# Modulated gated-convolution and state-space layer with input and output projections

A Trainium2 kernel in Tile, and a series of changes to it. Each change is traced through the code, then its result is given.

`phase_project` multiplies the modulated tokens by `w_in` in two passes of 1024 and 1088 tokens, taking 256 columns of weights per entry of `work`. Each operand is split into a high and a low F32R part. Groups 0 and 1 use plain block products, the loop over `range(2, last)` runs seven products per group from sums and differences of blocks, and `last_pair` finishes with block products that it sums in the banks. PE accumulates in eight single-slot PSUM banks, ACT and DVE split weights and empty banks, convolution work is queued with `push`, and gate and state work is hooked to (group, slot) pairs, with row tiles `row0` to `row7` passed from one user to the next. Results spill to DRAM, and `phase_mix` reads them back for the scan and the output projection; order comes from tracked tile accesses and from single slots per tag.

## The inputs

The reference program's inputs, by name, type and shape:

~~~text
x_prompt: float32 [1, 2048, 1024]
x_sample: float32 [1, 64, 1024]
state_conv_a: float32 [1, 1, 2, 1024]
state_conv_b: float32 [1, 1, 3, 2048]
state_ssm: float32 [1, 1, 16, 64, 128]
c_prompt: float32 [1, 1024]
c_sample: float32 [1, 1024]
w_mod: float32 [1, 1024, 3072]
b_mod: float32 [1, 3072]
norm_in_w: float32 [1, 1024]
w_in: float32 [1, 1024, 7184]
conv_a_w: float32 [1, 3, 1024]
norm_a_w: float32 [1, 1024]
conv_b_w: float32 [1, 4, 2048]
conv_b_b: float32 [1, 2048]
dt_bias: float32 [1, 16]
a_log: float32 [1, 16]
d_skip: float32 [1, 16]
norm_b_w: float32 [1, 1024]
w_out: float32 [1, 2048, 1024]
norm_f_w: float32 [1024]
~~~

## The kernel

This version passes the check below. Parts that the changes do not touch are left out, as marked.

~~~python
from collections import deque
from contextlib import ExitStack
import concourse.bass as bass
import concourse.tile as tile
from concourse import mybir
from concourse._compat import with_exitstack
F32 = mybir.dt.float32
F32R = mybir.dt.float32r
AF = mybir.ActivationFunctionType
ALU = mybir.AluOpType
D = 1024
NP_TOK = 2048
NS_TOK = 64
NTOK = NP_TOK + NS_TOK
KT = D // 128
NCH = 17
NH = 16
EPS = 1e-5
PASS = ((0, 512, ((0, 512),)), (1024, 544, ((0, 272), (272, 272))))
PRODS = ("A11", "S1", "S2", "S4", "S3", "A12", "A22")
COL_B, COL_C, COL_H, COL_G, COL_Z, COL_X, COL_DT = 0, 1024, 2048, 3072, 4096, 5120, 7168
@with_exitstack
# ... lines 23 to 29 left out
):
    nc = tc.nc
    PE, ACT, DVE, POOL, SP = nc.tensor, nc.scalar, nc.vector, nc.gpsimd, nc.sync
# ... lines 33 to 35 left out
    def tile_rows(ap):
        return ap.rearrange("k (t p) -> (k t) p", p=128)
    def pool(stack, name, bufs=1, **kw):
        return stack.enter_context(tc.tile_pool(name=name, bufs=bufs, **kw))
    dram = pool(ctx, "dram", space=bass.MemoryType.DRAM)
    xb_d = dram.tile([NCH, 128, 2, 8, 128], F32, tag="xb_d", name="xb_d")
    z_d = dram.tile([NCH, 128, 8, 128], F32, tag="z_d", name="z_d")
    va_d = dram.tile([NCH, 128, 8, 128], F32, tag="va_d", name="va_d")
    r_d = dram.tile([NCH * NH, 128], F32, tag="r_d", name="r_d")
    g_d = dram.tile([2, D], F32, tag="g_d", name="g_d")
    vb_d = dram.tile([128, 8, NS_TOK], F32, tag="vb_d", name="vb_d")
    s0_d = dram.tile([128, D], F32, tag="s0_d", name="s0_d")
    hs_d = dram.tile([128, KT, 1088], F32, tag="hs_d", name="hs_d")
    const = pool(ctx, "const")
    cst = const.tile([128, 256], F32, tag="cst", name="cst")
    ident, umask = cst[:, 0:128], cst[:, 128:256]
    ones = const.tile([128, 128], F32, tag="ones", name="ones")
    par = const.tile([128, 128], F32, tag="par", name="par")
    ini = const.tile([128, 80], F32, tag="ini", name="ini")
    stash = const.tile([128, 128], F32, tag="stash", name="stash")
    scol = const.tile([128, KT, 2], F32, tag="scol", name="scol")
    bcol = const.tile([128, KT, 2], F32, tag="bcol", name="bcol")
    cvec = const.tile([128, 2, KT], F32, tag="cvec", name="cvec")
    dcol = const.tile([128, 8], F32, tag="dcol", name="dcol")
    dt_t = const.tile([128, NCH, NH], F32, tag="dt_t", name="dt_t")
    acum = const.tile([128, NCH, NH], F32, tag="acum", name="acum")
    dend = const.tile([128, NCH, NH], F32, tag="dend", name="dend")
    cdec = const.tile([128, NCH, NH], F32, tag="cdec", name="cdec")
    rbs = const.tile([128, 1], F32, tag="rbs", name="rbs")
    mhalf = const.tile([128, 1], F32, tag="mhalf", name="mhalf")
    stats = pool(ctx, "stats", bufs=4)
    def ca_w(k, t):
        return par[:, k * 8 + t:k * 8 + t + 1]
    def na_w(t):
        return par[:, 24 + t:25 + t]
    def cb_w(k, t):
        return par[:, 32 + k * 16 + t:33 + k * 16 + t]
    def cb_b(t):
        return par[:, 96 + t:97 + t]
    def nb_w(t):
        return par[:, 112 + t:113 + t]
    def rsqrt_mean(ss, n, out):
        ms = stats.tile([128, 1], F32, tag="ms", name="ms")
        DVE.tensor_scalar(out=ms[:n], in0=ss, scalar1=1.0 / D, scalar2=EPS, op0=ALU.mult, op1=ALU.add)
        POOL.tensor_tensor(out=out, in0=ms[:n], in1=mhalf[:n], op=ALU.pow)
    wo = {}
    def phase_project():
        stack = ExitStack()
        psum = pool(stack, "ps1", bufs=1, space=bass.MemoryType.PSUM, reuse_waits="tile")
        hstack = ExitStack()
        ring = [4, 5, 6, 7]
        def bank(no=None):
            if no is None:
                no = ring.pop(0)
                ring.append(no)
            return psum.tile([128, 512], F32, tag=f"bank{no}", name=f"bank{no}")
        for no in range(8):
# ... lines 93 to 95 left out
        carry_b = lp.tile([128, 16, 3], F32, tag="carry_b", name="carry_b")
        carry_a = lp.tile([128, 8, 2], F32, tag="carry_a", name="carry_a")
        wdt = lp.tile([128, 12, 48], F32R, tag="wdt", name="wdt")
        bg, later, now = deque(), deque(), [0]
        def push(cost, fn, tags=(), ready=0):
            bg.append((ready, cost, frozenset(tags), fn))
        def after(fn, tags=(), wait=1):
            later.append((now[0] + wait, frozenset(tags), fn))
# ... lines 104 to 117 left out
            def mine(tags):
                return tag is None or tag in tags
# ... lines 120 to 128 left out
        def row(i, shape, name, dtype=F32):
            flush(i)
            return (hs1 if 2 <= i <= 5 else lp).tile(shape, dtype, tag=f"row{i}", name=name)
        hq = {}
        def h_tile(q, half):
            hq[q] = [home[q].tile([128, 4, half], F32R, tag=f"{kind}{q}", name=f"{kind}{q}") for kind in ("hi", "lo")]
            return hq[q]
        def split(src, hi, lo):
            ACT.copy(out=hi, in_=src)
            DVE.tensor_tensor(out=lo, in0=src, in1=hi.bitcast(F32), op=ALU.subtract)
# ... lines 139 to 144 left out
        raws = [hs1.tile([128, KT, 256], F32, tag=f"raw{i}", name=f"raw{i}") for i in range(2)]
# ... lines 146 to 153 left out
        def x_sums(xs, ss, i0=0, i1=4):
            for i, (off, n, t) in list(enumerate(xs))[i0:i1]:
                for h in range(2):
                    junk = lp.tile([128, 544], F32, tag="junk", name="junk")
                    ACT.activation(out=junk[:n, 0:512], in_=t[:n, h * 512:(h + 1) * 512], func=AF.Square,
                                   accum_out=ss[:n, i, h:h + 1])
        def x_ss():
            return stats.tile([128, 4, 2], F32, tag="ss", name="ss", bufs=2)
        def x_scale(xs, ss):
            w, n = len(xs), xs[0][1]
            ms = stats.tile([128, 4], F32, tag="ms4", name="ms4", bufs=2)
# ... lines 165 to 174 left out
        SRC = ((0, 0), (0, 1), (0, 0), (1, 1), None, (1, 0), (1, 0))
        wstate = {}
        def w_load(g):
            if g >= len(work):
                return
            raw = raws[g % 2] = hs1.tile([128, KT, 256], F32, tag=f"raw{g % 2}", name="raw")
            col = work[g][0]
            SP.dma_start(out=raw, in_=w_in[:, col:col + 256].rearrange("(k p) f -> p k f", p=128))
            wstate[g] = {"raw": raw, "w": {}}
        def quarter(raw, i, j):
            return raw[:, 4 * i:4 * i + 4, 128 * j:128 * j + 128]
        def sub(out, a, b):
            DVE.tensor_tensor(out=out, in0=a, in1=b, op=ALU.subtract)
        def w_src(g, j):
            st = wstate[g]
            return st["t3"] if SRC[j] is None else quarter(st["raw"], *SRC[j])
        def w_hi(g, j):
            w = lp.tile([128, 2, 4, 128], F32R, tag=f"w{j}", name=f"w{j}")
            wstate[g]["w"][j] = w
            ACT.copy(out=w[:, 0], in_=w_src(g, j))
        def w_lo(g, j):
            w = wstate[g]["w"][j]
            sub(w[:, 1], w_src(g, j), w[:, 0].bitcast(F32))
            st = wstate[g]
            raw = st["raw"]
            b11, b12, b21, b22 = (quarter(raw, *ij) for ij in ((0, 0), (0, 1), (1, 0), (1, 1)))
            if j == 0:
                st["t3"] = lp.tile([128, 4, 128], F32, tag="t3", name="t3")
                sub(st["t3"], b22, b12)
                sub(b12, b12, b11)
            elif j == 1:
                sub(b11, b22, b12)
            elif j == 5:
                sub(b21, b21, b11)
        W_COST = (2.1, 1.4, 0.7, 0.7, 0.7, 1.4, 0.7)
# ... lines 210 to 235 left out
        def evac(p, g, s):
            half = PASS[p][1]
            kind = work[g][1]
            if s < 3:
                keep[s] = lp.tile([128, 544], F32, tag=f"keep{s}", name=f"keep{s}")
# ... lines 241 to 258 left out
        def z_pair(t0):
            kind = {"base": 0, "gap": 0}
            def begin(p):
                kind["rows"] = [row(f, [128, 1088], "z_row") for f in range(2)]
            def done(p, f):
                t, n, r = t0 + f, 2 * PASS[p][1], kind["rows"][f]
                def dst(c0, c1, m):
                    return z_d[c0:c1, :, t, 0:m].rearrange("c p t -> p c t")
                def fin():
                    ACT.activation(out=r[:, 0:n], in_=r[:, 0:n], func=AF.Silu)
                    spill(dst, r, p, 0)
                after(fin, (f,))
            kind.update(begin=begin, done=done)
            return COL_Z + t0 * 128, kind
        def x_pair(t0):
            kind = {"base": 3, "gap": 3}
            def begin(p):
                kind["rows"] = []
                for f in range(2):
                    r, t = row(2 + f, [128, 1094], "raw_row"), t0 + f
                    kind["rows"].append(r)
                    if p == 0:
                        POOL.memset(r[:, 0:3], 0.0)
                    else:
                        POOL.tensor_copy(out=r[:, 0:3], in_=carry_b[:, t, :])
                        POOL.tensor_copy(out=r[:, 1027:1030], in_=ini[:, 16:64].rearrange("p (s t) -> p s t", t=16)[:, :, t])
            def done(p, f):
                t, r = t0 + f, kind["rows"][f]
                n = 1091 if p else 1024
                if t < 8:
                    half, slot = t // 4, t % 4
                else:
                    g = (t - 8) % 4
                    half, slot = g // 2, (4 if t < 12 else 6) + g % 2
                def dst(c0, c1, m):
                    return xb_d[c0:c1, :, half, slot, 0:m].rearrange("c p t -> p c t")
                held = {}
                tags = (2 + f, 4 + f)
                def first():
                    held["acc"] = row(4 + f, [128, 1094], "acc")
                    DVE.tensor_scalar(out=held["acc"][:, 0:n], in0=r[:, 0:n], scalar1=cb_w(0, t), scalar2=None, op0=ALU.mult)
                    if p == 0:
                        POOL.tensor_copy(out=carry_b[:, t, :], in_=r[:, 1024:1027])
                    else:
                        st = stash[:, 0:96].rearrange("p (q s t) -> p q s t", q=2, s=3)
                        POOL.tensor_copy(out=st[:, 0, :, t], in_=r[:, 1024:1027])
                        POOL.tensor_copy(out=st[:, 1, :, t], in_=r[:, 1091:1094])
                    for k in (3, 2, 1):
                        bg.appendleft((0, 1.3, frozenset(tags), lambda k=k: tap(k)))
                def tap(k):
                    acc = held["acc"]
                    DVE.scalar_tensor_tensor(out=acc[:, 0:n], in0=r[:, k:k + n], scalar=cb_w(k, t),
                                             in1=acc[:, 0:n], op0=ALU.mult, op1=ALU.add)
                    if k == 3:
                        after(fin, (4 + f,))
                def fin():
                    acc = held["acc"]
                    ACT.activation(out=acc[:, 0:n], in_=acc[:, 0:n], func=AF.Silu, bias=cb_b(t), scale=1.0)
                    spill(dst, acc, p, 3)
                push(0.7, first, (2 + f,))
            kind.update(begin=begin, done=done)
            return COL_X + t0 * 128, kind
        def a_pairs(t0):
            held = {}
            def c_begin(p):
                kc["rows"] = held["c"] = [row(f, [128, 1094], "c_row") for f in range(2)]
# ... lines 325 to 334 left out
            def h_done(p, f):
# ... lines 336 to 354 left out
                for k, cost in ((0, 0.7), (1, 1.3), (2, 1.3)):
                    push(cost, lambda k=k: tap(k), (f, 6 + f))
            def gb_begin(kind, name):
                def begin(p):
# ... lines 359 to 363 left out
            def times(p, f, r):
                c, n = held["c"][f], 1090 if p else 1024
                DVE.tensor_tensor(out=c[:, 0:n], in0=c[:, 0:n], in1=r[:, 0:n], op=ALU.mult)
            def g_done(p, f):
                r, n = kg["rows"][f], 1090 if p else 1024
                def fin():
                    ACT.activation(out=r[:, 0:n], in_=r[:, 0:n], func=AF.Silu)
                    push(1.3, lambda: times(p, f, r), (f, 6 + f), now[0])
                after(fin, (f, 6 + f))
            def dst(f):
                def at(c0, c1, m):
                    return va_d[c0:c1, :, t0 + f, 0:m].rearrange("c p t -> p c t")
                return at
            def b_done(p, f):
                r, c = kb["rows"][f], held["c"][f]
                def fin():
                    times(p, f, r)
                    after(lambda: spill(dst(f), c, p, 2), (f,))
                push(1.3, fin, (f, 6 + f))
            def b_last(f):
# ... lines 384 to 391 left out
                def store():
                    SP.dma_start(out=dst(f)(8, 16, 128), in_=c[:, 0:1024].rearrange("p (c t) -> p c t", t=128))
                return part, store
            kc = {"base": 0, "gap": 2, "begin": c_begin, "done": lambda p, f: None}
            kh = {"base": 2, "gap": 2, "begin": h_begin, "done": h_done}
            kg = {"base": 0, "gap": 2, "done": g_done}
# ... lines 398 to 401 left out
        def dt_parts():
            held = {}
            nn = NCH * NH
            def flat(t):
                return t.rearrange("p c h -> p (c h)")
            def load():
                held["raw"] = raw = lp.tile([128, 12, NH], F32, tag="dt_raw", name="dt_raw")
                SP.dma_start(out=raw[:, 0:8, :], in_=w_in[:, COL_DT:COL_DT + NH].rearrange("(k p) f -> p k f", p=128))
                POOL.memset(wdt[:, :, 32:48].bitcast(F32), 0.0)
                held["bias"] = stats.tile([128, NH], F32, tag="dtb", name="dtb", bufs=1)
                held["av"] = stats.tile([128, NH], F32, tag="alog", name="alog", bufs=1)
# ... lines 413 to 446 left out
            def softplus(r):
# ... lines 448 to 454 left out
                def one():
                    DVE.tensor_scalar(out=q, in0=e, scalar1=2.0, scalar2=None, op0=ALU.add)
                    DVE.reciprocal(out=q, in_=q)
# ... lines 458 to 461 left out
                def term(m):
                    DVE.tensor_tensor(out=sr, in0=sr, in1=q, op=ALU.mult)
                    DVE.tensor_scalar(out=sr, in0=sr, scalar1=2.0 / m, scalar2=None, op0=ALU.add)
# ... lines 465 to 472 left out
                for m in (11, 9, 7, 5, 3, 1):
                    push(0.7, lambda m=m: term(m), (r,))
                push(1.6, end, (r,))
            def decays(r):
# ... lines 477 to 495 left out
        gate_held = {}
        def gate_load(k, r):
            raw = row(r, [128, D], "raw_gate")
            SP.dma_start(out=raw, in_=w_mod.rearrange("(p k) n -> p k n", k=KT)[:, k, 2 * D:3 * D])
            gate_held[k] = raw
        def gate_part(k):
            raw = gate_held.pop(k)
            if k == 0:
                gate_held["no"] = ring.pop(0)
                gate_held["ps"] = bank(gate_held["no"])
            ps = gate_held["ps"]
            for j in range(4):
                PE.matmul(ps[32 * j:32 * j + 2, 0:256], cvec[:, :, k], raw[:, j * 256:(j + 1) * 256],
                          start=(k == 0), stop=(k == KT - 1))
            if k == KT - 1:
                gb = row(4, [128, 256], "gb")
                for j in range(4):
                    q, col = slice(32 * j, 32 * j + 2), slice(j * 256, (j + 1) * 256)
                    SP.dma_start(out=gb[q, 0:256], in_=b_mod[:, 2 * D + j * 256:2 * D + (j + 1) * 256]
                                 .partition_broadcast(2).rearrange("p o n -> p (o n)"))
                    DVE.tensor_tensor(out=gb[q, 0:256], in0=ps[q, 0:256], in1=gb[q, 0:256], op=ALU.add)
                    SP.dma_start(out=g_d[:, col], in_=gb[q, 0:256])
                ring.append(gate_held["no"])
        def load_state():
            it = gate_held["state"] = row(4, [128, 8, 128], "ssm_in")
            SP.dma_start(out=it, in_=state_ssm[0, 0].rearrange("(t e) q n -> (e q) t n", e=2))
        def turn_state():
            it = gate_held["state"]
            ot = row(5, [128, 8, 128], "ssm_t")
# ... lines 525 to 530 left out
        def sample_parts():
            c, n, held = 16, NS_TOK, {}
            sq = stats.tile([128, 2, NS_TOK], F32, tag="sqs", name="sqs", bufs=1)
# ... lines 534 to 598 left out
                xb, et, zt, st = (held[k] for k in ("xb", "et", "zt", "st"))
                py, po, ps = held["p"]
                py4, po4 = (t.rearrange("p (s t) -> p s t", t=128) for t in (py, po))
                h0, y = 8 * hf, xb[:, 0:4, :]
                for j in range(4):
                    DVE.scalar_tensor_tensor(out=xb[:, j, :], in0=xb[:, j, :], scalar=dcol[:, 4 * hf + j:4 * hf + j + 1],
                                             in1=py4[:, j, 0:n], op0=ALU.mult, op1=ALU.add)
                DVE.tensor_tensor(out=et, in0=po4[:, :, 0:n], in1=et, op=ALU.mult)
                DVE.tensor_tensor(out=y, in0=y, in1=et, op=ALU.add)
                DVE.tensor_tensor(out=zt, in0=y, in1=zt, op=ALU.mult)
                DVE.tensor_tensor(out=st.rearrange("p (h q) -> p h q", q=64), in0=st.rearrange("p (h q) -> p h q", q=64),
                                  in1=cdec[:, c, h0:h0 + 8].unsqueeze(2).to_broadcast([128, 8, 64]), op=ALU.mult)
                DVE.tensor_tensor(out=st, in0=ps, in1=st, op=ALU.add)
                SP.dma_start(out=vb_d[:, 4 * hf:4 * hf + 4, :], in_=zt)
                ACT.activation(out=et, in_=zt, func=AF.Square)
                DVE.tensor_reduce(out=sq[:, hf, :], in_=et.rearrange("p s t -> p t s"), axis=mybir.AxisListType.X, op=ALU.add)
            def store(hf):
                pt = bank()
                for j in range(4):
                    PE.transpose(pt[:, j * 128:(j + 1) * 128], held["st"][:, j * 128:(j + 1) * 128], ident)
                ACT.copy(out=held["ot"], in_=pt)
                SP.dma_start(out=ssm_s[0, 0].rearrange("(t e) q n -> (e q) t n", e=2)[:, 4 * hf:4 * hf + 4, :],
                             in_=held["ot"].rearrange("p (j t) -> p j t", t=128))
                if hf:
                    pr = bank()
                    for i in range(2):
                        PE.matmul(pr[:n, 0:1], sq[:, i, :], ones[:, 0:1], start=(i == 0), stop=(i == 1))
                    rsqrt_mean(pr[:n, 0:1], n, rbs[:n])
            return load, decay, ssd1, ssd2, join, store
        zs = [z_pair(2 * i) for i in range(4)]
        xs_ = [x_pair(2 * i) for i in range(8)]
        as_ = [a_pairs(2 * i) for i in range(4)]
        mixed = [[], []]
        for g in range(2):
            for i in range(4):
                mixed[0] += [as_[g][i], xs_[4 * g + i]]
                mixed[1] += [xs_[4 * g + i], as_[g][i]]
        tail = as_[2] + as_[3]
        work = [zs[0]] + mixed[0] + tail + zs[1:] + zs + mixed[1] + tail
        NP0 = 28
        hooks = {}
        def hook(g, s, fn):
            hooks.setdefault((g, s), []).append(fn)
        dt_load, dt_split, dt_project, dt_gather, dt_softplus, dt_decays, dt_turn = dt_parts()
        for k in range(8):
            hook(18 + k // 2, 1 + 3 * (k % 2), lambda k=k: gate_load(k, 2 + k % 2))
            hook(18 + k // 2 + (k % 2), 6 if k % 2 == 0 else 2, lambda k=k: gate_part(k))
        hook(16, 3, dt_load)
        hook(17, 0, dt_split)
        hook(18, 3, lambda: dt_project(0, 5))
        hook(18, 5, lambda: dt_gather(0))
        hook(22, 3, load_state)
        hook(23, 1, turn_state)
        xin = {}
        def store_h(t, k0, o, n):
            SP.dma_start(out=hs_d[:, k0:k0 + t.shape[1], o:o + n], in_=t[:, :, 0:n])
        def sample_x():
            xin["s"] = load_rows([16], [2])
            xin["ss"] = x_ss()
            x_sums(xin["s"], xin["ss"])
        def sample_h():
            (off, n, t), = xin["s"]
            pt = bank()
            for k in range(KT):
                PE.transpose(pt[:, k * 64:(k + 1) * 64], t[:n, k * 128:(k + 1) * 128], ident[:n, :n])
            o = row(3, [128, KT, 64], "h_s")
            for k in range(KT):
                ACT.activation(out=o[:, k, :], in_=pt[:, k * 64:(k + 1) * 64], func=AF.Identity,
                               scale=scol[:, k, 1:2], bias=bcol[:, k, 1:2])
            store_h(o, 0, 1024, 64)
        hook(22, 5, sample_x)
        hook(23, 0, lambda: x_scale(xin["s"], xin["ss"]))
        hook(23, 2, sample_h)
        def group_load(gi):
            xin[gi] = load_rows(range(8 + 4 * gi, 12 + 4 * gi), range(2, 6))
            xin[gi, "ss"] = x_ss()
        def group_turn(gi, j):
            o = row(6 + j % 2, [128, 2, 512], "h_g")
            for i in range(2):
                k = 2 * j + i
                pt = turn_x(xin[gi], k)
                ACT.activation(out=o[:, i, :], in_=pt, func=AF.Identity, scale=scol[:, k, 0:1], bias=bcol[:, k, 0:1])
            store_h(o, 2 * j, 512 * gi, 512)
        for gi, (gl, gt) in enumerate(((24 * 7, 25 * 7), (25 * 7 + 4, 26 * 7 + 3))):
            hook(gl // 7, gl % 7, lambda gi=gi: group_load(gi))
            for i in range(2):
                hook((gt - 3 + i) // 7, (gt - 3 + i) % 7, lambda gi=gi, i=i: x_sums(xin[gi], xin[gi, "ss"], 2 * i, 2 * i + 2))
            hook((gt - 1) // 7, (gt - 1) % 7, lambda gi=gi: x_scale(xin[gi], xin[gi, "ss"]))
            for j in range(4):
                hook((gt + j) // 7, (gt + j) % 7, lambda gi=gi, j=j: group_turn(gi, j))
        def temp(r, name, k0, o):
            ts = []
# ... lines 691 to 704 left out
        def second(s):
# ... lines 706 to 723 left out
            put(q, {"A11": tm["a"], "S1": b, "S2": b, "S4": b, "S3": a, "A12": c, "A22": tm["b"]}[q])
        hook(27, 0, second_in)
        for s in range(7):
            hook((27 * 7 + s + 1) // 7, (s + 1) % 7, lambda s=s: second(s))
        hook(30, 0, lambda: dt_project(1, 2))
        hook(30, 2, lambda: dt_gather(1))
        hook(30, 4, lambda: dt_softplus(3))
        hook(31, 2, lambda: dt_decays(3))
        hook(31, 4, lambda: dt_turn(4))
        sample = sample_parts()
        for hf, at in ((0, 48 * 7), (1, 49 * 7 + 5)):
            for fn, d in zip(sample, (0, 2, 4, 6, 8, 10)):
                hook((at + d) // 7, (at + d) % 7, lambda fn=fn, hf=hf: fn(hf))
        mods = ExitStack()
        mp = pool(mods, "mp", bufs=2, side="right", reuse_waits="tile")
        rows = mp.tile([128, 128], F32, tag="rows", name="rows", bufs=1)
        irow = mp.tile([80, 128], F32, tag="irow", name="irow", bufs=1)
        cpad = mp.tile([128, KT, 32], F32, tag="cpad", name="cpad", bufs=1)
# ... lines 742 to 744 left out
        def load_piece(g, j):
            t = mp.tile([128, 2, 512], F32, tag="praw", name="praw", bufs=8)
            SP.dma_start(out=t, in_=w_mod.rearrange("(p k) n -> p k n", k=KT)[:, 2 * j:2 * j + 2, g * 512:(g + 1) * 512])
            return t
        def mod_half(half, pieces):
            ps = bank()
            for kk in range(KT):
                for j in range(4):
                    raw = pieces[half + 2 * (j // 2)][kk // 2]
                    PE.matmul(ps[32 * j:32 * j + 32, 0:256], cpad[:, kk, :],
                              raw[:, kk % 2, 256 * (j % 2):256 * (j % 2) + 256], start=(kk == 0), stop=(kk == KT - 1))
            mrow = mp.tile([128, 256], F32, tag="mrow", name="mrow")
            ACT.copy(out=mrow, in_=ps[:, 0:256])
            pm = bank()
            for i in range(2):
                PE.transpose(pm[:, i * 128:(i + 1) * 128], mrow[:, i * 128:(i + 1) * 128], ident)
            m = stats.tile([128, 2, 4, 2], F32, tag="mcol", name="mcol", bufs=1)
            for i in range(2):
                DVE.tensor_copy(out=m[:, :, i::2, :],
                                in_=pm[:, i * 128:(i + 1) * 128].rearrange("p (a b q) -> p a b q", a=2, q=32)[:, :, :, 0:2])
            ks = slice(4 * half, 4 * half + 4)
            for a, col in ((0, bcol), (1, scol)):
                bm = ini[:, 64 + 8 * a + 4 * half:68 + 8 * a + 4 * half].unsqueeze(2).to_broadcast([128, 4, 2])
                DVE.tensor_tensor(out=col[:, ks, :], in0=m[:, a], in1=bm, op=ALU.add)
            nin = par[:, 120 + 4 * half:124 + 4 * half].unsqueeze(2).to_broadcast([128, 4, 2])
            DVE.scalar_tensor_tensor(out=scol[:, ks, :], in0=scol[:, ks, :], scalar=1.0, in1=nin, op0=ALU.add, op1=ALU.mult)
# ... lines 771 to 777 left out
        small.append((irow[0:16, :], tile_rows(state_conv_a[0, 0])))
        small.append((irow[16:64, :], tile_rows(state_conv_b[0, 0])))
        small.append((irow[64:80, :], tile_rows(b_mod)[0:16, :]))
        def load_mods(half):
            for j in range(4):
                for g in (half, half + 2):
                    pieces[g][j] = load_piece(g, j)
                    for _ in range(min(2, len(small))):
                        dst, src = small.pop(0)
                        SP.dma_start(out=dst, in_=src)
        ring[:] = list(range(8))
        POOL.memset(ones, 1.0)
        POOL.memset(mhalf, -0.5)
        POOL.memset(cpad, 0.0)
        stg_stack = ExitStack()
        stg = pool(stg_stack, "stg", bufs=1, reuse_waits="tile")
        stage = {q: stg.tile([128, 4, 512], F32, tag=f"st{q}", name=f"st{q}") for q in ("A11", "A21", "A12", "A22")}
        first = [load_rows(range(4), range(4)), load_rows(range(4, 8), range(4, 8))]
        load_mods(0)
        w_load(0)
        DVE.tensor_copy(out=cpad[:, :, 0:2], in_=cvec.rearrange("p s k -> p k s"))
        for h, xs in enumerate(first):
            ss = x_ss()
            x_sums(xs, ss)
            x_scale(xs, ss)
            for k in range(KT):
                pt = turn_x(xs, k)
                dst = stage[("A11", "A12", "A21", "A22")[2 * h + k // 4]][:, k % 4, :]
                if k % 2:
                    ACT.copy(out=dst, in_=pt)
                else:
                    DVE.tensor_copy(out=dst, in_=pt)
        pt = bank()
        PE.transpose(pt[:, 0:128], rows, ident)
        PE.transpose(pt[:, 128:208], irow, ident[0:80, 0:80])
        DVE.tensor_copy(out=par, in_=pt[:, 0:128])
        DVE.tensor_copy(out=ini, in_=pt[:, 128:208])
        plain = {g: {} for g in range(2)}
        def plain_w(g, j):
            tag = (j, (4, 5, 6, 3)[j])[g]
            w = plain[g][j] = lp.tile([128, 2, 4, 128], F32R, tag=f"w{tag}", name=f"w{tag}")
            split(quarter(wstate[g]["raw"], j // 2, j % 2), w[:, 0], w[:, 1])
        def block(q, k):
            kk = k + (4 if q in ("A12", "A22") else 0)
            t = stage[q][:, k, :]
            hi, lo = (x[k // 2][:, k % 2, :] for x in rows21) if q == "A21" else (x[:, k, :] for x in hq[q])
            def step():
                if q in ("A21", "A12"):
                    ACT.activation(out=t, in_=t, func=AF.Identity, scale=scol[:, kk, 0:1], bias=bcol[:, kk, 0:1])
                else:
                    DVE.tensor_scalar(out=t, in0=t, scalar1=scol[:, kk, 0:1], scalar2=bcol[:, kk, 0:1], op0=ALU.mult, op1=ALU.add)
            return step, t, hi, lo
        def run(tasks):
            held = None
            for step, t, hi, lo in tasks + [(None,) * 4]:
                if step:
                    step()
                    ACT.copy(out=hi, in_=t)
                if held:
                    DVE.tensor_tensor(out=held[2], in0=held[0], in1=held[1].bitcast(F32), op=ALU.subtract)
                held = (t, hi, lo) if step else None
        def plain_product(g, q, j):
            i, f = j // 2, j % 2
            c = 2 * (q in ("A21", "A22")) + f
            if i == 0:
                plain[g]["ps", c] = bank(4 * g + c)
            ps = plain[g]["ps", c]
            w = plain[g][j]
            for k in range(4):
                hi, lo = (x[k // 2][:, k % 2, :] for x in rows21) if q == "A21" else (x[:, k, :] for x in hq[q])
                for n, (a, x) in enumerate(((0, hi), (0, lo), (1, hi))):
                    PE.matmul(ps, w[:, a, k, :], x, start=(i == 0 and k == 0 and n == 0), stop=(i == 1 and k == 3 and n == 2))
            if i:
                ACT.copy(out=work[g][1]["rows"][f][:, 512 * (c // 2):512 * (c // 2) + 512], in_=ps)
        plain_w(0, 0)
        mod_half(0, pieces)
        ring[:] = [4, 5, 6, 7]
        load_mods(1)
        w_load(1)
        for q in ("A11", "A12", "A22"):
            h_tile(q, 512)
        run([block("A11", k) for k in range(4)])
        plain_product(0, "A11", 0)
        plain_w(0, 1)
        plain_product(0, "A11", 1)
        rows21 = [[row(4 + 2 * n + i, [128, 2, 512], "a21", F32R) for i in range(2)] for n in range(2)]
        run([block("A21", k) for k in range(4)])
        plain_product(0, "A21", 0)
        plain_product(0, "A21", 1)
        plain_w(0, 2)
        plain_w(0, 3)
        mod_half(1, pieces)
        mods.close()
        w_load(2)
        for q in ("S1", "S2"):
            home[q] = home.get("S1") or pool(hstack, "hs2", bufs=1, side="right", reuse_waits="tile")
        for q in ("S2", "S1"):
            h_tile(q, 544)
        plain_w(1, 0)
        plain_w(1, 1)
        plain_product(1, "A11", 0)
        plain_product(1, "A11", 1)
        run([block(q, k) for q in ("A12", "A22") for k in range(4)])
        work[0][1]["begin"](0)
        for q in ("A12", "A22"):
            for j in (2, 3):
                plain_product(0, q, j)
        plain_w(1, 2)
        plain_w(1, 3)
# ... lines 887 to 889 left out
        for f in range(2):
            work[0][1]["done"](0, f)
        S = [row(2 + i, [128, 2, 512], "stS") for i in range(2)]
        S3 = [row(6 + i, [128, 2, 512], "stS3") for i in range(2)]
# ... lines 894 to 899 left out
            def step():
                DVE.tensor_tensor(out=t, in0=a, in1=b, op=op)
            return step, t
        def first_w(j):
            w_hi(2, j)
            w_lo(2, j)
        for q in ("S1", "S2"):
            h_tile(q, 512)
            run([sum_task(q, k) + tuple(x[:, k, :] for x in hq[q]) for k in range(4)])
            first_w(0 if q == "S1" else 1)
        first_w(2)
        work[1][1]["begin"](0)
        for q in ("A12", "A22"):
            for j in (3, 2):
# ... lines 914 to 923 left out
        for q in ("S4", "S3"):
            h_tile(q, 512)
            t = S if q == "S4" else S3
            run([(lambda: None, t[k // 2][:, k % 2, :]) + tuple(x[:, k, :] for x in hq[q]) for k in range(4)])
        for j in (3, 4, 5):
            first_w(j)
        def last_w(j):
            raw = wstate[last]["raw"]
            src = quarter(raw, *((0, 0), (0, 1), (1, 0), (1, 1), (1, 0), (1, 1))[j])
            if j >= 4:
                sub(src, src, quarter(raw, 0, j - 4))
            w = wstate[last]["w"][j] = lp.tile([128, 2, 4, 128], F32R, tag=f"w{j}", name=f"w{j}")
            split(src, w[:, 0], w[:, 1])
        def last_pair():
            w, units = wstate[last]["w"], PASS[1][2]
            pss = {(f, h): [bank(2 * (f + 2 * h) + u) for u in range(2)] for h in range(2) for f in range(2)}
            for q, h, js in (("S1", 1, (0, 1)), ("A22", 1, (4, 5)), ("A12", 0, (2, 3)), ("A11", 0, (0, 1))):
                hi, lo = hq[q]
                for f, j in enumerate(js):
                    for u, (o, n) in enumerate(units):
                        for k in range(4):
                            for i, (a, x) in enumerate(((0, hi), (0, lo), (1, hi))):
                                PE.matmul(pss[f, h][u][:, 0:n], w[j][:, a, k, :], x[:, k, o:o + n],
                                          start=(q in ("A12", "S1") and k == 0 and i == 0),
                                          stop=(q in ("A11", "A22") and k == 3 and i == 2))
            hstack.close()
            p1 = mix["sp1"] = pool(ctx, "sp1", side="right", reuse_waits="tile")
            state = mix["state"] = p1.tile([128, 2, 512], F32, tag="state", name="state")
            prefetch(0, 0)
            tails = [p1.tile([128, D], F32, tag="lt", name="wo_raw", bufs=2) for _ in range(2)]
            p1.tile([128, 8, 128], F32, tag="xb", name="xb_", bufs=2)
            wop = pool(ctx, "wop", side="right", reuse_waits="tile")
            for k in (0, 1, 2, 3, 4, 5, 7, 8, 9, 10, 11, 12, 13, 14, 15, 6):
                wo[k] = (wop.tile([128, D], F32R, tag=f"woh{k}", name=f"woh{k}"),
                         wop.tile([128, D], F32R, tag=f"wol{k}", name=f"wol{k}"))
            raw_o = {}
            homes = ["w6", "row6", "row7", None, None, "w6", "row6", "row7", "w6", "row6", "row7", "w6"]
            def load_o(k):
                raw_o[k] = lp.tile([128, D], F32, tag=homes[k], name="wo_raw") if homes[k] else tails.pop(0)
                SP.dma_start(out=raw_o[k], in_=w_out[k * 128:(k + 1) * 128, :])
            va = mix["va"] = state[:, 1, :].rearrange("p (s t) -> p s t", t=NS_TOK)
            ends = [as_[3][3][1]["last"](f) for f in range(2)]
            def evac_last(h, sample):
                for f in range(2):
                    for u, (o, n) in enumerate(units):
                        ends[f][0](pss[f, h][u], 544 * h + o, n, sample)
            for k in range(5):
                load_o(k)
            for k in range(12):
                split_wo(k, raw_o.pop(k))
                if k + 5 < 8 or 5 <= k <= 8:
                    load_o(k + 5 if k < 3 else k + 3)
                if k == 4:
                    decay(0, 0)
                    prefetch(0, 1)
                    SP.dma_start(out=va[:, 0:6, :], in_=va_d[16, :, 0:6, 0:NS_TOK])
                if k == 6:
                    decay(0, 1)
                if k == 8:
                    evac_last(1, True)
                    evac_last(1, False)
            evac_last(0, False)
            for f in range(2):
                ends[f][1]()
        credit = 0.0
        last = len(work) - 1
        for g in range(2, last):
            p = int(g >= NP0)
            slot_us = 2.75 if p == 0 else 3.05
            for s in range(7):
# ... lines 994 to 999 left out
                if s == 2:
                    work[g][1]["begin"](p)
                tg, tj = (g, 6) if s == 0 else (g + 1, s - 1)
                if tg < last:
                    w_hi(tg, tj)
                for fn in hooks.get((g, s), ()):
                    fn()
# ... lines 1007 to 1009 left out
                if tg < last:
                    w_lo(tg, tj)
                elif s > 0:
                    last_w(s - 1)
                evac(p, g, s)
                if s == 4:
                    work[g][1]["done"](p, 1)
                if s == 6:
                    work[g][1]["done"](p, 0)
        flush()
        last_pair()
# ... lines 1021 to 1028 left out
    def ntok(c):
        return 128 if c < 16 else 64
    def prefetch(c, hf):
        p = mix["sp1"]
        xb = p.tile([128, 8, 128], F32, tag="xb", name="xb", bufs=2)
        SP.dma_start(out=xb, in_=xb_d[c, :, hf])
        rb = p.tile([128, 8, 128], F32, tag="rb", name="rb")
        SP.dma_start(out=rb, in_=r_d[c * 16 + hf * 8:c * 16 + hf * 8 + 8, :].partition_broadcast(128))
        loads[c, hf] = [xb, rb]
    def prefetch_z(c, hf):
        zt = mix["sp"].tile([128, 4, 128], F32, tag="zt", name="zt", bufs=2)
        SP.dma_start(out=zt, in_=z_d[c, :, hf * 4:hf * 4 + 4, :])
        loads[c, hf].append(zt)
    def decay(c, hf):
        h0, rb = hf * 8, loads[c, hf][1]
        lt = mix["sp1"].tile([128, 8, 128], F32, tag="lt", name="lt", bufs=2)
# ... lines 1045 to 1048 left out
    def phase_mix():
# ... lines 1050 to 1052 left out
        def bank(tag):
            return psum.tile([128, 512], F32, tag=tag, name=tag, bufs=5 if tag == "sd" else 3)
        def prefetch_va(c):
            va = sp.tile([128, 8, 128], F32, tag="va", name="va")
            SP.dma_start(out=va, in_=va_d[c])
            return va
        def prefetch_x(c):
            xr = sp.tile([128, D], F32, tag="xr", name="xr", bufs=2)
            SP.dma_start(out=xr[:ntok(c)], in_=x_prompt[c * 128:c * 128 + 128, :] if c < 16 else x_sample)
            return xr
        def grow(c, hf):
            if not c:
                return None
            et = sp.tile([128, 4, 128], F32, tag="et", name="et")
# ... lines 1067 to 1071 left out
        def ssd1(c, hf):
# ... lines 1073 to 1082 left out
            bc = sp.tile([128, 4, 128], F32, tag="bc", name="bc")
            xd = sp.tile([128, 8, 64], F32, tag="xd", name="xd")
            xe = sp.tile([128, 8, 64], F32, tag="xe", name="xe")
# ... lines 1086 to 1113 left out
        def join1(c, hf):
            xb = loads[c, hf][0]
            et, py4, po4, ps = held[c, hf]
            yt = sp.tile([128, 4, 128], F32, tag="yt", name="yt", bufs=2)
# ... lines 1118 to 1124 left out
        def join2(c, hf):
# ... lines 1126 to 1128 left out
            if hf == 0:
                vb_of[c] = sp.tile([128, 8, 128], F32, tag="vb", name="vb")
# ... lines 1131 to 1138 left out
        def store_state():
            for hf in range(2):
                ot = sp.tile([128, 4, 128], F32, tag="yt", name="ssm_out", bufs=2)
# ... lines 1142 to 1146 left out
        def split_act(v, n, tag):
            hl = sp.tile([128, 2, 8, 128], F32R, tag=tag, name=tag)
            ACT.copy(out=hl[:, 0, :, 0:n], in_=v[:, :, 0:n])
            return hl
        def split_dve(v, n, hl):
            DVE.tensor_tensor(out=hl[:, 1, :, 0:n], in0=v[:, :, 0:n], in1=hl[:, 0, :, 0:n].bitcast(F32), op=ALU.subtract)
        def square(v, n):
            ACT.activation(out=v[:, :, 0:n], in_=v[:, :, 0:n], func=AF.Square)
        def sum_sq(v, n, tag):
            sq = stats.tile([128, 128], F32, tag="sq" + tag, name="sq" + tag, bufs=1)
# ... lines 1157 to 1159 left out
        def inv_rms(sq, n, tag):
            pr = bank("sd")
            PE.matmul(pr[:n, 0:1], sq[:, 0:n], ones[:, 0:1], start=True, stop=True)
            r = stats.tile([128, 1], F32, tag=tag, name=tag, bufs=2)
# ... lines 1164 to 1179 left out
        def out_mm(hl, k0, c, nn):
            return out_lo(hl, k0, c, nn, out_hi(hl, k0, c, nn))
        def take_a(c, ps, r):
            n = ntok(c)
            t = sp.tile([128, 512], F32, tag="t", name="t", bufs=2)
# ... lines 1185 to 1192 left out
        def end_rms(c, ss):
            n = ntok(c)
            DVE.tensor_tensor(out=ss[:n, 0:1], in0=ss[:n, 0:1], in1=ss[:n, 1:2], op=ALU.add)
            rf = stats.tile([128, 1], F32, tag="rf", name="rf")
# ... lines 1197 to 1204 left out
        vb = sp.tile([128, 8, 128], F32, tag="vb", name="vb_s")
# ... lines 1206 to 1209 left out
        for k, tag, bufs in ((12, "xr", 2), (13, "xr", 2), (14, "gate", 1), (15, "nf", 1)):
            raw_o[k] = sp.tile([128, D], F32, tag=tag, name="wo_raw", bufs=bufs)
# ... lines 1212 to 1244 left out
        gate = sp.tile([128, D], F32, tag="gate", name="gate")
        nf = sp.tile([128, D], F32, tag="nf", name="nf")
        SP.dma_start(out=gate, in_=g_d[1].partition_broadcast(128))
        SP.dma_start(out=nf, in_=norm_f_w.partition_broadcast(128))
        ss = stats.tile([128, 2], F32, tag="fs", name="fs", bufs=2)
# ... lines 1250 to 1254 left out
        tail = sp.tile([128, 128], F32, tag="yt", name="tail", bufs=2)
        ACT.copy(out=tail, in_=pt[:, 0:128])
        SP.dma_start(out=tile_rows(conv_b_p[0, 0]), in_=tail[0:48, :])
        SP.dma_start(out=tile_rows(conv_b_s[0, 0]), in_=tail[48:96, :])
        SP.dma_start(out=tile_rows(conv_a_p[0, 0]), in_=tail[96:112, :])
        SP.dma_start(out=tile_rows(conv_a_s[0, 0]), in_=tail[112:128, :])
        def ends(c, t, ps, r, xr, ss):
            rf = []
            return (lambda: take_b(c, 1, t, ps, r, xr, ss), lambda: rf.append(end_rms(c, ss)),
                    lambda: scale_out(c, xr, rf[0]))
        pending = ends(16, t1, pb, rbs, xr, ss)
        xr = prefetch_x(0)
        for c in range(16):
# ... lines 1268 to 1319 left out
            ss = stats.tile([128, 2], F32, tag="fs", name="fs", bufs=2)
# ... lines 1321 to 1332 left out
_INS = ["x_prompt", "x_sample", "state_conv_a", "state_conv_b", "state_ssm", "c_prompt", "c_sample",
        "w_mod", "b_mod", "norm_in_w", "w_in", "conv_a_w", "norm_a_w", "conv_b_w", "conv_b_b",
        "dt_bias", "a_log", "d_skip", "norm_b_w", "w_out", "norm_f_w"]
_OUTS = [(1, 2048, 1024), (1, 64, 1024), (1, 1, 2, 1024), (1, 1, 3, 2048), (1, 1, 16, 64, 128),
         (1, 1, 2, 1024), (1, 1, 3, 2048), (1, 1, 16, 64, 128)]
def kernel(**inputs):
# ... lines 1339 to 1346 left out
    for name, a in [(n, _np.ascontiguousarray(inputs[n])) for n in _INS] + [("consts", consts)]:
        arrays[f"in_{name}_dram"] = a
        args.append(nc.dram_tensor(f"in_{name}_dram", a.shape, _mybir.dt.from_np(a.dtype), kind="ExternalInput").ap())
    for i, shape in enumerate(_OUTS):
        args.append(nc.dram_tensor(f"out_{i}_dram", shape, _mybir.dt.float32, kind="ExternalOutput").ap())
# ... lines 1352 to 1356 left out
~~~

## The check

Each version is built for the chip and then run in the instruction-level simulator with its race detector on. The run must end, and the outputs must be finite and agree with the reference within bounds. A version can fail by a data race (a PSUM bank conflict among them), a semaphore race, a deadlock, NaN or inf, wrong values, a read of memory that it has not written, or a refusal by the build. The simulator fills memory that was never written with NaN and refuses most reads of bytes that still belong to an earlier tile. Tile gives a tile its slot at its first write; tiles of one tag take their slots in the order in which the code first writes them, while other ready work may be reordered; a deadlock over slots is found when the kernel is built.

## Change 1, to the kernel above

~~~diff
--- before.py
+++ after.py
@@ -807,6 +807,9 @@
                     ACT.copy(out=dst, in_=pt)
                 else:
                     DVE.tensor_copy(out=dst, in_=pt)
+        for j in range(6):
+            w_hi(0, j)
+            w_lo(0, j)
         pt = bank()
         PE.transpose(pt[:, 0:128], rows, ident)
         PE.transpose(pt[:, 128:208], irow, ident[0:80, 0:80])
@@ -953,7 +956,7 @@
             tails = [p1.tile([128, D], F32, tag="lt", name="wo_raw", bufs=2) for _ in range(2)]
             p1.tile([128, 8, 128], F32, tag="xb", name="xb_", bufs=2)
             wop = pool(ctx, "wop", side="right", reuse_waits="tile")
-            for k in (0, 1, 2, 3, 4, 5, 7, 8, 9, 10, 11, 12, 13, 14, 15, 6):
+            for k in (7, 8, 0, 1, 2, 3, 4, 5, 9, 10, 11, 12, 13, 14, 15, 6):
                 wo[k] = (wop.tile([128, D], F32R, tag=f"woh{k}", name=f"woh{k}"),
                          wop.tile([128, D], F32R, tag=f"wol{k}", name=f"wol{k}"))
             raw_o = {}
~~~

The change runs `w_hi(0, j)` and `w_lo(0, j)` for six values of `j` after the first transposes, and creates the `wop` tiles for 7 and 8 first. Two things are to be checked: whether the quarters of `raw0` that `plain_w(0, j)` splits still hold the loaded columns of `w_in`, and whether each `split_wo` write waits for the last `last_pair` reads of the bytes it takes.

`w_load(0)` fills `raw0`, and `quarter(raw, i, j)` names its four blocks b11, b12, b21 and b22. `w_lo` writes some of them in place. With j = 0 it leaves b12 − b11 in b12, with j = 1 it leaves b22 minus that new b12 in b11, and with j = 5 it subtracts the new b11 from b21. `range(6)` includes all three writes, so only b22 keeps loaded columns.

`plain_w(0, j)` stands later in the code and splits quarters (0, 0), (0, 1), (1, 0) and (1, 1) of the same tile, so it reads altered bytes for j = 0, 1 and 2. `plain_product` sums j = 0 and 2 for f = 0, and j = 1 and 3 for f = 1. Both `z_row` tiles of `zs[0]` are therefore wrong over all 1024 tokens of pass 0.

At the second place every `last_pair` matmul is traced before `hstack.close()` and before any `split_wo`, so each overlapping write waits on an earlier read. What breaks is the gate in `z_d`, and with it the first 1024 prompt tokens of output 0. Pass 1 loads its weights afresh, and the state outputs do not read `z_d`.

Verdict: it gives wrong values.

Result: the version gave wrong values.

~~~text
output 0 (1, 2048, 1024): relative error 2.796e-01 (under 2e-2 is asked for); farthest at (0, 1002, 796): -4.647541046142578 for 10.226259231567383
output 1 (1, 64, 1024): relative error 1.448e-06 (under 2e-2 is asked for); farthest at (0, 21, 914): -2.183798313140869 for -2.1837544441223145
output 2 (1, 1, 2, 1024): relative error 8.917e-07 (under 2e-2 is asked for); farthest at (0, 0, 0, 814): -8.264200210571289 for -8.264209747314453
output 3 (1, 1, 3, 2048): relative error 6.262e-07 (under 2e-2 is asked for); farthest at (0, 0, 2, 192): -0.5705051422119141 for -0.5705080628395081
output 4 (1, 1, 16, 64, 128): relative error 2.941e-06 (under 2e-2 is asked for); farthest at (0, 0, 2, 62, 53): 4.40204381942749 for 4.402058124542236
[cut]
~~~

## Change 2, to the kernel above

~~~diff
--- before.py
+++ after.py
@@ -953,7 +953,7 @@
             tails = [p1.tile([128, D], F32, tag="lt", name="wo_raw", bufs=2) for _ in range(2)]
             p1.tile([128, 8, 128], F32, tag="xb", name="xb_", bufs=2)
             wop = pool(ctx, "wop", side="right", reuse_waits="tile")
-            for k in (0, 1, 2, 3, 4, 5, 7, 8, 9, 10, 11, 12, 13, 14, 15, 6):
+            for k in (7, 8, 0, 1, 2, 3, 4, 5, 9, 10, 11, 12, 13, 14, 15, 6):
                 wo[k] = (wop.tile([128, D], F32R, tag=f"woh{k}", name=f"woh{k}"),
                          wop.tile([128, D], F32R, tag=f"wol{k}", name=f"wol{k}"))
             raw_o = {}
~~~

The change creates the `wop` tiles `woh7`, `wol7`, `woh8` and `wol8` before those of 0 to 5, leaving the order of the `split_wo` calls as it was. Two things are to be checked: whether each `split_wo` write can wait for the last `last_pair` reads of the bytes under its tile without a cycle, and whether every later use finds its tile through the key of `wo`.

The matmuls of `last_pair` read only `w[j]` and the `hq` tiles. They write `bank(2 * (f + 2 * h) + u)`, which gives eight different banks 0 to 7, and the code empties those banks only later, through `evac_last`. All these matmuls are traced before `hstack.close()`, so none needs a `split_wo` result. A `split_wo` write that lands on bytes of a closed pool waits on reads that already stand ahead of it, and the waits run in one direction.

The 32 `wop` tiles are all [128, D] F32R with one tag each, so the new order can only exchange places of 4096 bytes per partition and keeps the total. No tag has a second tile to wait for. The sources also pass on cleanly: `w6` carries 0, 5, 8, 11, `row6` carries 1, 6, 9 and `row7` carries 2, 7, 10, each loaded after the `split_wo` of its predecessor.

The new tuple lists each of 0 to 15 once. `wo[k]` and both tags come from the same k, and `split_wo(k, ...)` passes that number, so the key finds its own pair whatever the insertion order.

Verdict: it passes the check.

Result: the version passed the check.

## Change 3, on top of change 2

~~~diff
--- before.py
+++ after.py
@@ -647,8 +647,8 @@
         hook(17, 0, dt_split)
         hook(18, 3, lambda: dt_project(0, 5))
         hook(18, 5, lambda: dt_gather(0))
-        hook(22, 3, load_state)
-        hook(23, 1, turn_state)
+        hook(21, 3, load_state)
+        hook(22, 1, turn_state)
         xin = {}
         def store_h(t, k0, o, n):
             SP.dma_start(out=hs_d[:, k0:k0 + t.shape[1], o:o + n], in_=t[:, :, 0:n])
~~~

The change moves the hooks of `load_state` and `turn_state` one group earlier, to (21, 3) and (22, 1). Two things are to be checked: whether every use of `ssm_in` in `row4` is issued before `gate_part(7)` takes `row4` for `gb`, and whether the `bank()` calls of `turn_state` stay off the bank in `gate_held["no"]` while its accumulation is open.

`gate_load(7, 3)` is hooked at (21, 4) and `gate_part(7)` at (18 + 3 + 1, 2) = (22, 2). The loop visits groups and slots in ascending order. `load_state` at (21, 3) takes `row(4, ...)` for `ssm_in`, and `turn_state` at (22, 1) fetches it from `gate_held["state"]`, one slot before `gate_part(7)` takes `row(4, ...)` for `gb`. The first write of `gb` waits for accesses that are all issued ahead of it. The gate's raw tiles alternate between rows 2 and 3, and `group_load(0)` asks for rows 2 to 5 only at (24, 0). The key `"state"` differs from `"no"`, `"ps"` and the integer keys.

The ring has held 4 to 7 since the prologue. `gate_part(0)` at (18, 6) does `ring.pop(0)` and does not append that number again until k == KT − 1, in `gate_part(7)`. At (22, 1) the ring therefore does not list that bank. `bank()` without an argument pops a listed number and appends it again, so it cannot draw `gate_held["no"]`. The eight-step accumulation stays alone in its bank and closes at (22, 2).

Verdict: it passes the check.

Result: the version passed the check.

## Change 4, on top of change 2

~~~diff
--- before.py
+++ after.py
@@ -851,7 +851,6 @@
                 ACT.copy(out=work[g][1]["rows"][f][:, 512 * (c // 2):512 * (c // 2) + 512], in_=ps)
         plain_w(0, 0)
         mod_half(0, pieces)
-        ring[:] = [4, 5, 6, 7]
         load_mods(1)
         w_load(1)
         for q in ("A11", "A12", "A22"):
~~~

The change removes `ring[:] = [4, 5, 6, 7]`, so that after `mod_half(0, pieces)` `bank()` goes on rotating through all eight banks. Two things are to be checked: whether the banks that `mod_half(1, pieces)` draws are distinct from those in which `plain_product(0, ...)` has sums open, and whether later `bank()` calls and `gate_part` stay off the banks that the main loop's products hold.

`ring[:] = list(range(8))` starts the rotation at bank 0. The sixteen `turn_x` calls each return one 512-column `pt`, the transpose of `rows` and `irow` draws one bank, and `mod_half(0, pieces)` draws `ps` and `pm`. That is 19 draws. `plain_product` names its bank and does not rotate the ring. Draw 20, the `ps` of `mod_half(1, pieces)`, is therefore bank 3.

`plain_product(0, "A21", 1)` has c = 3 and opens bank 3 earlier in the code. Its sum ends in `plain_product(0, "A22", 3)`, whose `ACT.copy` is the last use. The tag has one slot, so the first matmul of `mod_half(1, pieces)` waits for that copy. The copy needs `hq["A22"]`, which `block("A22", k)` fills using `scol[:, kk, 0:1]` with kk from 4 to 7. `mod_half(1, pieces)` writes exactly those columns, after its own matmuls. The circle is closed.

At the second place the ring would still list all eight banks when `gate_part(0)` pops one at (18, 6). That lies in the main loop, behind the circle in the prologue, so the build stops with a deadlock first.

Verdict: it deadlocks.

Result: the version deadlocked.

~~~text
DeadlockException: Deadlock detected!
Tile bank3_499 (needed by I-500, InstMatmult from kernel.py::754) is waiting for a slot of tag 'bank3' (without tag= or offset=, a tile's tag is its name) of pool 'ps1' (bufs=1); all of that tag's slots are held by bank3_480.
Tile raw_669 (needed by I-670, InstDMACopy from kernel.py::182) is waiting for a slot of tag 'raw1' of pool 'hs1' (bufs=1); all of that tag's slots are held by raw_402.
If the tiles on a line above must be live at the same time, raise bufs= for their tag or give some of them another tag.
  line 1351, in kernel: with _tile.TileContext(nc) as tc:
~~~
